# A change to a kernel

A Trainium2 kernel in raw Bass for eight cores. Each change is traced through the code before it is run; then its result is given, and at the end why.

## The inputs

From the reference program:

~~~python
D_MODEL = 1024
BATCH = 16
SEQ = 2048
DEPTH = 2
CHUNK = 64
N_A_LAYERS = DEPTH // 2
N_B_LAYERS = DEPTH - N_A_LAYERS
GMLP_BLOCK = 128
GMLP_WIDTH = D_MODEL
GMLP_GROUPS = 8
GMLP_GROUP_DIM = GMLP_WIDTH // GMLP_GROUPS
N_HEADS = 16
HEAD_DIM = D_MODEL // N_HEADS
LEFT_CHUNKS = 8
BAND = (LEFT_CHUNKS + 1) * CHUNK
PAD = LEFT_CHUNKS * CHUNK
REL_CLIP = 128
REL_SIZE = 2 * REL_CLIP + 1
D_FF = ((8 * D_MODEL // 3 + 127) // 128) * 128
CONV_WIDTH = 3
EPS = 1e-6
NEG_INF = -1e30
def setup_inputs(seed: int = 0) -> dict:
    key = jax.random.key(seed)
    ks = jax.random.split(key, 20)
    nrm = lambda k, shape, s: jax.random.normal(k, shape, jnp.float32) * s
    gain = lambda k, shape: 1.0 + nrm(k, shape, 0.02)
    HD = N_HEADS * HEAD_DIM
    return {
        "x": nrm(ks[0], (BATCH, SEQ, D_MODEL), 1.0),
        "a_norm_g": gain(ks[1], (N_A_LAYERS, D_MODEL)),
        "a_w_in": nrm(ks[2], (N_A_LAYERS, D_MODEL, 2 * GMLP_WIDTH), D_MODEL ** -0.5),
        "a_v_norm_g": gain(ks[3], (N_A_LAYERS, GMLP_WIDTH)),
        "a_w_s": nrm(ks[4], (N_A_LAYERS, GMLP_GROUPS, GMLP_BLOCK, GMLP_BLOCK), GMLP_BLOCK ** -0.5),
        "a_b_s": 1.0 + nrm(ks[5], (N_A_LAYERS, GMLP_GROUPS, GMLP_BLOCK), 0.01),
        "a_w_out": nrm(ks[6], (N_A_LAYERS, GMLP_WIDTH, D_MODEL), GMLP_WIDTH ** -0.5),
        "kv_norm_g": gain(ks[7], (D_MODEL,)),
        "w_kv": nrm(ks[8], (D_MODEL, 2 * HD), D_MODEL ** -0.5),
        "b_norm_g": gain(ks[9], (N_B_LAYERS, D_MODEL)),
        "b_w_q": nrm(ks[10], (N_B_LAYERS, D_MODEL, HD), D_MODEL ** -0.5),
        "b_rel_bias": nrm(ks[11], (N_B_LAYERS, N_HEADS, REL_SIZE), 0.5),
        "b_w_o": nrm(ks[12], (N_B_LAYERS, HD, D_MODEL), HD ** -0.5),
        "f_norm_g": gain(ks[13], (DEPTH, D_MODEL)),
        "f_w_in": nrm(ks[14], (DEPTH, D_MODEL, 2 * D_FF), D_MODEL ** -0.5),
        "f_conv_w": nrm(ks[15], (DEPTH, CONV_WIDTH, 2 * D_FF), CONV_WIDTH ** -0.5),
        "f_conv_b": nrm(ks[16], (DEPTH, 2 * D_FF), 0.01),
        "f_w_down": nrm(ks[17], (DEPTH, D_FF, D_MODEL), D_FF ** -0.5),
        "final_norm_g": gain(ks[18], (D_MODEL,)),
    }
~~~

## The kernel

This version passes the check below. Parts that the changes do not touch are left out, as marked.

~~~python
import numpy as np
from contextlib import ExitStack
import concourse.bass as bass
import concourse.mybir as mybir
from concourse.bass_utils import run_bass_kernel_spmd
F32 = mybir.dt.float32
BF16 = mybir.dt.bfloat16
AF = mybir.ActivationFunctionType
ALU = mybir.AluOpType
D = 1024
NTOK = 4096
SEQ = 2048
DFF = 2816
EPS = 1e-6
SB_BYTES = 212000
# ... lines 16 to 25 stand in the diff
        self.es = es
        self.big = es.enter_context(nc.sbuf_tensor("big", [128, SB_BYTES // 2], BF16))
        self.ps = es.enter_context(nc.psum_tensor("ps", [128, 4096], F32))
        self.psb = self.ps.bitcast(BF16)
        self.off = ZONE_C
# ... lines 31 to 36 stand in the diff
        self.g_q = self.const([8], F32)
        self.cb = self.const([16], F32)
        self.ncb = self.const([16], F32)
        self.row_gain = self.const([1024], F32)
        self.junk = self.const([1024], BF16)
        self.identf = self.at(ZONE_W + 21 * 4096, [128], F32)
        self.s_ident = self.sem("ident_step")
        self.s_ga = self.sem("a_gain_in")
        self.s_par = self.sem("params_in")
        self.s_scaled = self.sem("params_scaled")
    def sem(self, name):
        return self.es.enter_context(self.nc.semaphore(name))
    def sems(self, name, n):
        return [self.sem("%s%d" % (name, i)) for i in range(n)]
    def const(self, shape, dtype):
        start = self.off
        self.off += (int(np.prod(shape)) * (4 if dtype == F32 else 2) + 31) // 32 * 32
        assert self.off <= SB_BYTES, "SBUF overflow: %d" % self.off
        return self.at(start, shape, dtype)
    def at(self, start, shape, dtype):
        nbytes = int(np.prod(shape)) * (4 if dtype == F32 else 2)
        ap = self.big[:, start // 2: start // 2 + nbytes // 2]
        if dtype == F32:
            ap = ap.bitcast(F32)
        if len(shape) == 2:
            ap = ap.rearrange("p (a b) -> p a b", a=shape[0], b=shape[1])
        elif len(shape) == 3:
            ap = ap.rearrange("p (a b c) -> p a b c", a=shape[0], b=shape[1], c=shape[2])
        return ap
    def bank(self, b, n=512):
        return self.ps[:, b * 512: b * 512 + n]
    def bank_bf(self, b):
        return self.psb[:, b * 1024:(b + 1) * 1024].rearrange("p (k t) -> p k t", k=8, t=128)
    def unit(self, u):
        return self.ps[:, u * 1024:(u + 1) * 1024]
    def pe_transposes(self, e, src, bank):
        ins = None
        for k in range(8):
            ins = e.transpose(out=self.psb[:, bank * 1024 + k * 128: bank * 1024 + (k + 1) * 128],
                              in_=src[:, k * 128:(k + 1) * 128], identity=self.ident)
        return ins
    def dve_gain_copy(self, e, out, bank, gain):
        return e.tensor_tensor(out=out, in0=self.bank_bf(bank), in1=gain.unsqueeze(2).to_broadcast([128, 8, 128]),
                               op=ALU.mult)
    def pool_consts(self, e):
        e.memset(self.identf, 0.0).then_inc(self.s_ident, 1)
        e.wait_ge(self.s_ident, 1)
        e.affine_select(out=self.identf, in_=self.identf, pattern=[[-1, 128]], compare_op=ALU.not_equal,
                        fill=1.0, base=0, channel_multiplier=1).then_inc(self.s_ident, 1)
# ... lines 86 to 93 left out
    def sp_params(self, e, w):
        e.dma_start(out=self.g_a, in_=w["a_gcol"][:, :]).then_inc(self.s_ga, 16)
        for l in range(2):
            e.dma_start(out=self.g_f[l], in_=w["f_gcol%d" % l][:, :]).then_inc(self.s_par, 16)
            e.dma_start(out=self.cw[l].rearrange("p a b -> p (a b)"), in_=w["f_cw%d" % l][:, :]).then_inc(self.s_par, 16)
# ... lines 99 to 101 left out
class Power:
    def __init__(self, core, name):
        self.core = core
        self.st = core.const([4, 4], F32)
# ... lines 106 to 110 left out
    def pool_power(self, e, n):
        st = self.st[:, n % 4, :]
        e.wait_ge(self.summed, n + 1)
        e.tensor_scalar(out=st[:, 1:2], in0=st[:, 0:1], scalar1=1.0 / D, scalar2=EPS, op0=ALU.mult,
                        op1=ALU.add).then_inc(self.meaned, 1)
# ... lines 116 to 120 left out
class Rows:
    def __init__(self, core, h_d):
        self.core, self.h_d = core, h_d
        self.hn = [core.at(ZONE_X + 4096 * i, [1024], F32) for i in range(2)]
        self.hr = [core.at(ZONE_X + 8192 + 4096 * i, [1024], F32) for i in range(2)]
        self.xn = [core.at(ZONE_X + 16384 + 2048 * i, [1024], BF16) for i in range(4)]
        self.hnT_at = ZONE_X + 24576
# ... lines 128 to 133 left out
        self.s_hnT = core.sem("hnT")
# ... lines 135 to 162 left out
    def pe_transpose(self, e, m, bank):
        e.wait_ge(self.s_xn, m + 1)
        self.core.pe_transposes(e, self.xn[m % 4], bank).then_inc(self.s_T, 1)
    def pe_pair(self, e, ring, pair):
        u = ring.pe_wait(e, "T", pair)
        self.pe_transpose(e, 2 * pair, 2 * u)
        self.pe_transpose(e, 2 * pair + 1, 2 * u + 1)
class Ring:
# ... lines 171 to 173 left out
    def use(self, sem, value, *what):
        self.turn[what] = len(self.taken)
        self.taken.append((sem, value))
    def unit(self, *what):
        return self.turn[what] % 4
    def pe_wait(self, e, *what):
        r = self.turn[what]
        if r >= 4:
            e.wait_ge(*self.taken[r - 4])
        return r % 4
class PhaseA:
    NTL = NTOK // 256
    def __init__(self, core, rows, ring, w):
        self.core, self.rows, self.ring, self.w = core, rows, ring, w
        c = core
        self.Wu = c.at(ZONE_D, [8, 1024], BF16)
        self.Wv = c.at(ZONE_D + 16384, [8, 1024], BF16)
        self.Wo_a = c.at(ZONE_D + 32768, [6, 1024], BF16)
        self.v = [c.at(ZONE_G + 4096 * i, [1024], F32) for i in range(2)]
        self.prod = c.at(ZONE_G + 8192, [8, 256], BF16)
        self.wsT = c.at(ZONE_G + 12288, [8, 128], BF16)
        self.bsb = c.at(ZONE_G + 14336, [8, 128], F32)
        self.Wo_b = c.at(ZONE_G + 18432, [2, 1024], BF16)
        self.u = c.at(ZONE_G + 22528, [8, 256], F32)
        self.vn = [c.at(ZONE_G + 30720 + 2048 * i, [1024], BF16) for i in range(2)]
        self.hnT = c.at(rows.hnT_at, [8, 256], BF16)
        self.wsb = c.at(ZONE_W + 21 * 4096 + 2048, [8, 128], BF16)
# ... lines 201 to 211 left out
        self.s_V = c.sem("a_V")
# ... lines 213 to 219 left out
        ring.use(rows.s_hnT, 2, "T", 0)
        self.count_uv(0)
        ring.use(self.s_wsT, 1, "wsT")
        ring.use(rows.s_hnT, 4, "T", 1)
        for t in range(self.NTL):
            ring.use(self.s_prod, 2 * t + 1, "S", t, 0)
            ring.use(self.s_prod, 2 * t + 2, "S", t, 1)
            if t + 1 < self.NTL:
                self.count_uv(t + 1)
            ring.use(rows.s_hnT, 2 * (t + 2) + 2, "T", t + 2)
            ring.use(self.s_h, 2 * t + 1, "O", t, 0)
            ring.use(self.s_h, 2 * t + 2, "O", t, 1)
    def count_uv(self, t):
        self.ring.use(self.s_u, 2 * t + 1, "U", t, 0)
        self.ring.use(self.s_u, 2 * t + 2, "U", t, 1)
        self.ring.use(self.s_v, 2 * t + 1, "V", t, 0)
        self.ring.use(self.s_v, 2 * t + 2, "V", t, 1)
    def ps(self, *what):
        return self.core.unit(self.ring.unit(*what))
# ... lines 239 to 254 left out
    def pe_wsT(self, e):
        u = self.ring.pe_wait(e, "wsT")
        e.wait_ge(self.s_ws, 16)
        for g in range(8):
            ins = e.transpose(out=self.core.psb[:, u * 2048 + g * 128: u * 2048 + (g + 1) * 128],
                              in_=self.wsb[:, g, :], identity=self.core.ident)
        ins.then_inc(self.s_wsT_pe, 1)
    def pe_U(self, e, t):
        e.wait_ge(self.rows.s_hnT, 2 * t + 2)
        for s in range(2):
            u = self.ring.pe_wait(e, "U", t, s)
            if t == 0:
                e.wait_ge(self.s_wu[s], 16)
            for fl in range(4):
                f = 4 * s + fl
                out = self.core.ps[:, u * 1024 + fl * 256: u * 1024 + (fl + 1) * 256]
                for k in range(8):
                    ins = e.matmul(out, lhsT=self.Wu[:, k, f * 128:(f + 1) * 128], rhs=self.hnT[:, k, :],
                                   start=(k == 0), stop=(k == 7))
            ins.then_inc(self.s_U, 1)
    def pe_V(self, e, t):
        if t == 0:
            e.wait_ge(self.s_wv, 32)
        for b in range(2):
            u = self.ring.pe_wait(e, "V", t, b)
            for half in range(2):
                for k in range(8):
                    ins = e.matmul(self.core.bank(2 * u + half), lhsT=self.hnT[:, k, b * 128:(b + 1) * 128],
                                   rhs=self.Wv[:, k, half * 512:(half + 1) * 512], start=(k == 0), stop=(k == 7))
            ins.then_inc(self.s_V, 1)
    def pe_S(self, e, t):
# ... lines 286 to 288 left out
        for s in range(2):
            u = self.ring.pe_wait(e, "S", t, s)
            for gl in range(4):
                g = 4 * s + gl
                for b in range(2):
                    at = u * 1024 + gl * 256 + b * 128
                    ins = e.matmul(self.core.ps[:, at:at + 128], lhsT=self.vn[b][:, g * 128:(g + 1) * 128],
                                   rhs=self.wsT[:, g, :], start=True, stop=True)
            ins.then_inc(self.s_S, 1)
    def pe_O(self, e, t):
# ... lines 299 to 301 left out
        for b in range(2):
            u = self.ring.pe_wait(e, "O", t, b)
            for half in range(2):
                for k in range(8):
                    ins = e.matmul(self.core.bank(2 * u + half), lhsT=self.prod[:, k, b * 128:(b + 1) * 128],
                                   rhs=self.Wo(k)[:, half * 512:(half + 1) * 512], start=(k == 0), stop=(k == 7))
            ins.then_inc(self.s_O, 1)
# ... lines 309 to 322 left out
    def act_u(self, e, t, s):
# ... lines 324 to 326 left out
        e.activation(out=self.u[:, 4 * s:4 * s + 4, :].rearrange("p a b -> p (a b)"), in_=self.ps("U", t, s),
                     func=AF.Gelu_apprx_tanh).then_inc(self.s_u, 1)
    def act_v(self, e, t, b):
        m = 2 * t + b
        e.wait_ge(self.s_V, m + 1)
        if t >= 1:
            e.wait_ge(self.s_vn, m - 1)
        e.activation(out=self.v[b], in_=self.ps("V", t, b), func=AF.Gelu_apprx_tanh).then_inc(self.s_v, 1)
# ... lines 335 to 338 left out
    def dve(self, e, f0):
# ... lines 340 to 342 left out
        self.dve_hnT(e, 0)
        c.dve_scale_params(e)
        e.wait_ge(self.s_wsT_pe, 1)
        e.tensor_copy(out=self.wsT, in_=c.bank_bf(2 * self.ring.unit("wsT"))).then_inc(self.s_wsT, 1)
# ... lines 347 to 349 left out
        self.dve_vn(e, 0, 0)
        self.dve_hnT(e, 1)
        self.dve_vn(e, 0, 1)
        for t in range(self.NTL):
            self.dve_bias(e, t, 0)
            self.dve_bias(e, t, 1)
            self.dve_prod(e, t, 0)
            self.dve_prod(e, t, 1)
            if t + 1 < self.NTL:
                self.dve_vn(e, t + 1, 0)
# ... lines 360 to 369 stand in the diff
            self.dve_residual(e, t, 1)
    def dve_hnT(self, e, t):
        u = self.ring.unit("T", t)
        e.wait_ge(self.s_V, 2 * t)
        for b in range(2):
            e.wait_ge(self.rows.s_T, 2 * t + b + 1)
            self.core.dve_gain_copy(e, self.hnT[:, :, b * 128:(b + 1) * 128], 2 * u + b,
                                    self.core.g_a).then_inc(self.rows.s_hnT, 1)
    def dve_vn(self, e, t, b):
        m = 2 * t + b
# ... lines 380 to 382 left out
    def dve_bias(self, e, t, s):
        ps = self.ps("S", t, s).rearrange("p (g b i) -> p g b i", g=4, b=2, i=128)
        bias = self.bsb[:, 4 * s:4 * s + 4, :].unsqueeze(2).to_broadcast([128, 4, 2, 128])
        e.wait_ge(self.s_S, 2 * t + s + 1)
        e.tensor_tensor(out=ps, in0=ps, in1=bias, op=ALU.add).then_inc(self.s_Sb, 1)
    def dve_prod(self, e, t, s):
# ... lines 389 to 392 left out
        e.tensor_tensor(out=self.prod[:, 4 * s:4 * s + 4, :].rearrange("p a b -> p (a b)"),
                        in0=self.ps("S", t, s), in1=self.u[:, 4 * s:4 * s + 4, :].rearrange("p a b -> p (a b)"),
                        op=ALU.mult).then_inc(self.s_prod, 1)
    def dve_residual(self, e, t, b):
# ... lines 397 to 400 left out
        e.tensor_tensor(out=hr, in0=self.ps("O", t, b), in1=hr, op=ALU.add).then_inc(self.s_h, 1)
    def pool(self, e, f0):
# ... lines 403 to 421 left out
        for t in range(self.NTL):
            if 1 <= t <= 11:
# ... lines 424 to 426 left out
                f0.pool_win(e, 2 * t - 2)
                f0.pool_win(e, 2 * t - 1)
            self.rows.power.pool_power(e, 2 * (t + 2))
            self.rows.power.pool_power(e, 2 * (t + 2) + 1)
            if t + 1 < self.NTL:
                self.vnorm.pool_power(e, 2 * (t + 1))
                self.vnorm.pool_power(e, 2 * (t + 1) + 1)
        e.wait_ge(self.s_U, 2 * self.NTL)
        for q in range(0, 4):
            f0.pool_wd(e, q)
        e.wait_ge(self.s_V, 2 * self.NTL)
# ... lines 438 to 443 stand in the diff
        rows, w = self.rows, self.w
        rows.sp_norm(e, 0)
        rows.sp_norm(e, 1)
        self.core.sp_params(e, w)
        e.dma_start(out=self.gvb, in_=w["a_v_norm_g"].partition_broadcast(128)).then_inc(self.s_row, 16)
        e.dma_start(out=self.bsb.rearrange("p a b -> p (a b)"),
                    in_=w["a_b_s"][0].partition_broadcast(128)).then_inc(self.s_row, 16)
        rows.sp_norm(e, 2)
        rows.sp_norm(e, 3)
        rows.sp_norm(e, 4)
# ... lines 454 to 463 left out
class PhaseF:
    TT = 512
    NTL = NTOK // 512
    SQUARE_AT = {3: 0, 8: 1, 13: 2, 18: 3}
    SCALE_AT = {5: 0, 10: 1, 15: 2, 20: 3}
    WD_PIECES = 11
    def __init__(self, core, rows, w, l):
        self.core, self.rows, self.w, self.l = core, rows, w, l
        self.final = l == 1
        self.base = (32, 96)[l]
        c = core
        n = "f%d_" % l
        TT, NTL = self.TT, self.NTL
        if l == 0:
            at = [ZONE_W + 4096 * q for q in range(22)]
# ... lines 479 to 500 stand in the diff
        self.s_s0 = c.sem(n + "tap0")
        self.s_silu = c.sem(n + "silu")
        self.s_prod = c.sem(n + "prod")
        self.s_D = c.sem(n + "D")
        self.s_res = c.sem(n + "residual")
        self.s_fin = c.sem(n + "final") if self.final else None
        self.s_gfb = c.sem(n + "final_gain_in") if self.final else None
        if l == 0:
            self.win_first = {0: (self.s_win[0], 16 * 22)}
        else:
            self.win_first = {0: (self.s_win[0], 16 * 5), 4: (self.s_win[1], 16 * 4), 8: (self.s_win[2], 16 * 4),
                              12: (self.s_win[3], 16 * 4), 16: (self.s_win[4], 16 * 6)}
    def count(self, ring):
# ... lines 514 to 521 stand in the diff
                    pair = self.pair_ahead(t, b)
                    ring.use(self.rows.s_hnT, 2 * pair + 2, "T", pair)
    def pair_ahead(self, t, b):
        pair = self.base // 2 + 2 * (t + 1) + b
        if b < 2 and t + 1 < self.NTL or b == 0 and not self.final:
            return pair
        return None
    def up_weight(self, j, half, k):
        p = self.piece[2 * (j // 2) + half]
        if p is None:
            return self.split[j % 2][:, k, :]
# ... lines 533 to 542 stand in the diff
                self.pe_up(e, t, j)
            for b in range(4):
                self.pe_down(e, t, b)
                if self.pair_ahead(t, b) is not None:
# ... lines 547 to 563 stand in the diff
        if t == 0 and b == 0:
            e.wait_ge(self.s_wd, 16 * self.WD_PIECES)
        if b == 0:
            e.wait_ge(self.s_prod, 22 * t + 20)
        for k in range(22):
            if b == 0 and k == 20:
                e.wait_ge(self.s_prod, 22 * (t + 1))
            for half in range(2):
                ins = e.matmul(self.core.bank(2 * u + half), lhsT=self.gated[:, k, b * 128:(b + 1) * 128],
                               rhs=self.Wd[:, k, half * 512:(half + 1) * 512], start=(k == 0), stop=(k == 21))
        ins.then_inc(self.s_D, 1)
    def act(self, e, acc_free):
        e.wait_ge(self.core.s_par, 16 * 7)
        e.wait_ge(*acc_free)
        for t in range(self.NTL):
            for j in range(22):
# ... lines 580 to 583 left out
                m = self.base + 4 * (t + 1)
                if j in self.SQUARE_AT and (t + 1 < self.NTL or not self.final):
                    self.rows.act_square(e, m + self.SQUARE_AT[j])
                if j in self.SCALE_AT and (t + 1 < self.NTL or not self.final):
                    self.rows.act_scale(e, m + self.SCALE_AT[j])
            self.act_silu(e, t, 21)
            if self.final:
                for b in range(4):
                    m = 4 * t + b
                    e.wait_ge(self.s_res, m + 1)
                    if m >= 1:
                        e.wait_ge(self.fnorm.summed, m)
                    self.fnorm.act_square(e, m, self.rows.hr[m % 2], self.core.junk)
# ... lines 597 to 612 stand in the diff
            for j in range(22):
                self.dve_taps(e, t, j, 0)
# ... lines 615 to 626 stand in the diff
                    attention.dve_hnT(e, 0, 1, 2 * u + 1, (self.s_up, 44 * self.NTL))
                if self.final and b >= 1:
# ... lines 629 to 661 stand in the diff
        h = self.rows.hr[m % 2]
        e.wait_ge(self.rows.s_hr[m % 2], 16 * (m // 2 + 1))
        e.wait_ge(self.s_D, 4 * t + b + 1)
        e.tensor_tensor(out=h, in0=self.ps("D", t, b), in1=h, op=ALU.add).then_inc(self.s_res, 1)
    def dve_final(self, e, t, b):
        m = 4 * t + b
        h = self.rows.hr[m % 2]
        if m == 0:
            e.wait_ge(self.s_gfb, 16)
        e.wait_ge(self.fnorm.ready, m + 1)
        e.scalar_tensor_tensor(out=h, in0=h, scalar=self.fnorm.value(m), in1=self.gfb, op0=ALU.mult,
                               op1=ALU.mult).then_inc(self.s_fin, 1)
    def pool(self, e, gated_free, attention):
        e.wait_ge(*gated_free)
# ... lines 676 to 681 stand in the diff
                    self.rows.power.pool_power(e, m + self.SQUARE_AT[j])
                if t + 1 == self.NTL and not self.final and j >= 4 and j % 4 == 0 and j <= 16:
                    attention.pool_weight(e, j // 4 - 1, (self.s_up, 44 * t + 2 * j))
            self.pool_prod(e, t, 21)
# ... lines 686 to 691 stand in the diff
        src = self.w["f_w_in%d" % self.l][:, col:col + 256].rearrange("(k p) n -> p k n", p=128)
        group = min((q + 3) // 4 - 1, 4) if self.final and q > 4 else 0
        if self.piece[q] is not None:
            e.dma_start(out=self.piece[q], in_=src).then_inc(self.s_win[group], 16)
        else:
            for part in range(2):
                e.dma_start(out=self.split[part], in_=src[:, :, part * 128:(part + 1) * 128]).then_inc(
                    self.s_win[group], 16)
    def pool_wd(self, e, q):
        e.dma_start(out=self.Wd[:, 2 * q:2 * q + 2, :],
                    in_=self.w["f_w_down%d" % self.l][256 * q:256 * (q + 1), :].rearrange(
                        "(a p) n -> p a n", a=2, p=128)).then_inc(self.s_wd, 16)
    def pool_prod(self, e, t, j):
        n = t * 22 + j
# ... lines 706 to 712 stand in the diff
        for t in range(self.NTL):
            m = self.base + 4 * t
            ahead = t + 1 < self.NTL or not self.final
            if ahead:
                rows.sp_norm(e, m + 4)
                rows.sp_norm(e, m + 5)
            rows.sp_residual(e, m)
            rows.sp_residual(e, m + 1)
            if ahead:
                rows.sp_norm(e, m + 6)
                rows.sp_norm(e, m + 7)
            if t + 1 == self.NTL and not self.final:
                attention.sp_bias(e, (self.s_up, 44 * t + 40))
# ... lines 726 to 730 left out
class PhaseB:
    NTL = NTOK // 256
    PER_SEQ = SEQ // 256
# ... lines 734 to 738 left out
    SPARE = {3: ("OT", 0), 4: ("OT", 1), 6: ("T", 0), 7: ("T", 1)}
    SECOND = [("T", 0), ("T", 1)]
    TAIL = [("OT", 0), ("OT", 1), ("wo", 0), ("wo", 1), ("wo", 2), ("wo", 3)]
    AHEAD = {"K": 1, "Q": 1, "V": 1, "T": 2, "OT": -1, "wo": -1}
# ... lines 743 to 745 left out
    def __init__(self, core, rows, ring, w, f0):
        self.core, self.rows, self.w, self.f0 = core, rows, w, f0
        c = core
        self.W = [c.at(ZONE_W + 16384 * i, [8, 1024], BF16) for i in range(4)]
        self.Wk, self.Wq, self.Wv, self.Wo = self.W
        self.KT = c.at(ZONE_W + 65536, [8, 1024], BF16)
        self.btile = c.at(ZONE_W + 65536, [16, 2, 128], F32)
        self.E = c.at(ZONE_W + 81920, [16, 2, 128], BF16)
        self.V = c.at(ZONE_D, [8, 16, 66], BF16)
        self.Qz = [c.at(ZONE_D + 16896 + 8192 * i, [8, 512], BF16) for i in range(2)]
        self.PT = [c.at(ZONE_D + 33280 + 5120 * i, [2560], BF16) for i in range(2)]
        self.O_sb = [c.at(ZONE_G + 22528 + 4096 * i, [2, 1024], BF16) for i in range(2)]
        self.OT = c.at(ZONE_G + 30720, [8, 256], BF16)
        self.hnT_kv = c.at(rows.hnT_at, [8, 256], BF16)
        self.hnT_q = c.at(rows.hnT_at + 4096, [8, 256], BF16)
        self.rc = [c.const([4], F32) for _ in range(2)]
# ... lines 762 to 768 left out
        self.s_pV = c.sem("b_pV")
# ... lines 770 to 772 left out
        self.s_V = c.sem("b_V")
# ... lines 774 to 788 left out
        self.before = {u: ring.taken[n - 1 - (n - 1 - u) % 4] for u in range(4)}
# ... lines 790 to 805 left out
        for t in range(self.NTL):
            for p in self.SPARE:
                if self.spare(t, p) is not None:
# ... lines 809 to 815 left out
    def in_range(self, name, tt):
        return 0 <= tt < self.NTL + (2 if name == "T" else 0)
    def taken_out(self, name, tt, q):
        return {"T": (self.rows.s_hnT, self.BASE + 2 * tt + q + 1), "K": (self.s_K, 4 * tt + q + 1),
                "Q": (self.s_Q_act, 2 * tt + q + 1) if q < 2 else (self.s_Q_dve, 2 * tt + q - 1),
                "V": (self.s_V, 4 * tt + q + 1), "OT": (self.s_OT, 2 * tt + q + 1),
# ... lines 822 to 852 left out
    def masks_before(self, t):
        return 8 * sum(1 for m in self.masked if m < t)
    def pe(self, e):
# ... lines 856 to 858 left out
        for t in range(self.NTL):
            for p in range(8):
# ... lines 861 to 864 left out
                if self.spare(t, p) is not None:
# ... lines 866 to 871 left out
    def pe_beside(self, e, work, t):
        for name, q in work:
# ... lines 874 to 879 left out
            if name in ("T", "OT"):
# ... lines 881 to 884 left out
            if name == "Q":
                e.wait_ge(self.rows.s_hnT, self.BASE + 2 * tt + 2)
                self.pe_cols(e, b, self.Wq, self.hnT_q, q).then_inc(self.s_pQ, 1)
            if name == "V":
                self.pe_rows(e, b, self.hnT_kv, self.Wv, q).then_inc(self.s_pV, 1)
# ... lines 890 to 892 left out
    def pe_transpose(self, e, name, tt, q, bank):
        if name == "T":
            self.rows.pe_transpose(e, self.BASE + 2 * tt + q, bank)
        else:
            e.wait_ge(self.s_O, 8 * (tt + 1))
            self.core.pe_transposes(e, self.O_sb[tt % 2][:, q, :], bank).then_inc(self.s_pOT, 1)
    def pe_cols(self, e, b, W, src, q):
        for prl in range(2):
            pr = 2 * q + prl
            for k in range(8):
                ins = e.matmul(self.core.bank(b)[:, prl * 256:(prl + 1) * 256], lhsT=W[:, k, pr * 128:(pr + 1) * 128],
                               rhs=src[:, k, :], start=(k == 0), stop=(k == 7))
        return ins
    def pe_rows(self, e, b, src, W, q):
        blk, half = q // 2, q % 2
        for k in range(8):
            ins = e.matmul(self.core.bank(b), lhsT=src[:, k, blk * 128:(blk + 1) * 128],
                           rhs=W[:, k, half * 512:(half + 1) * 512], start=(k == 0), stop=(k == 7))
        return ins
    def pe_score(self, e, t, p, g):
# ... lines 913 to 927 left out
        base = self.score_at(n)
        Q = self.Qz[t % 2][:, p, :]
        Qb = Q.rearrange("p (a b) -> p a b", a=2, b=256)
        for r, place in self.blocks(t, g):
            K = self.KT[:, p, self.key_rows(t, r)]
            if g < 2:
                ins = e.matmul(self.core.ps[:, base + place * 512: base + (place + 1) * 512], lhsT=K, rhs=Q,
                               start=True, stop=True)
            else:
                b = 1 if r == 1 else 0
                out = self.core.ps[:, base + place * 256: base + (place + 1) * 256].rearrange(
                    "p (a b) -> p a b", a=2, b=128)
                ins = e.matmul(out, lhsT=K, rhs=Qb[:, :, b * 128:(b + 1) * 128], start=True, stop=True)
        ins.then_inc(self.s_S, 1)
    def pe_pv(self, e, n):
        t, p = n // 8, n % 8
        PT = self.PT[n % 2]
        i = t % self.PER_SEQ
        if p == 0:
            e.wait_ge(self.s_V, 4 * t + 4)
# ... lines 948 to 955 left out
        for b in range(2):
            keys = [r for r in ((0, -1, -2, -3, -4), (1, 0, -1, -2, -3))[b] if 2 * i + r >= 0]
            for odd in range(2):
                at = self.pv_at(n) + (2 * b + odd) * 66
                for r in keys:
# ... lines 961 to 966 left out
                    ins = e.matmul(self.core.ps[:, at:at + 65], lhsT=PT[:, col:col + 128],
                                   rhs=self.V[:, (2 * t + r) % 8, 2 * p + odd, 0:65],
                                   start=(r == keys[0]), stop=(r == keys[-1]))
        ins.then_inc(self.s_pv, 1)
    def act_E(self, e):
        e.wait_ge(self.core.s_scaled, 2)
        e.wait_ge(self.s_btile, 16)
        e.wait_ge(self.f0.s_up, 44 * self.f0.NTL)
# ... lines 975 to 994 left out
    def q_parts(self, t, q):
        src = self.core.bank(self.bank_of("Q", t, q)).rearrange("p (a b) -> p a b", a=2, b=256)
        dst = self.Qz[t % 2][:, 2 * q:2 * q + 2, :].rearrange("p a (o b) -> p a o b", o=2, b=256)
        return [(dst[64 * o:64 * o + 64, :, o, :], src[64 * o:64 * o + 64]) for o in range(2)]
    def act_Q(self, e, t, q):
        e.wait_ge(self.s_pQ, 4 * t + q + 1)
        if t < 2 and q == 0:
            e.wait_ge(self.f0.s_D, 4 * self.f0.NTL)
        for dst, src in self.q_parts(t, q):
            ins = e.activation(out=dst, in_=src, func=AF.Copy)
        ins.then_inc(self.s_Q_act, 1)
    def act_exp(self, e, t, p, g):
# ... lines 1007 to 1010 left out
        base = self.score_at(n)
        places = [place for _, place in self.blocks(t, g)]
# ... lines 1013 to 1017 left out
        e.activation(out=self.PT[pair % 2][:, g * 1024 + a: g * 1024 + z], in_=self.core.ps[:, base + a: base + z],
                     func=AF.Exp).then_inc(self.s_exp, 1)
    def dve(self, e, f1):
        for key in self.BESIDE:
            self.dve_beside(e, self.BESIDE[key], -1, f1)
        self.dve_beside(e, self.SECOND, -1, f1)
        for t in range(self.NTL):
            for p in range(8):
                self.dve_mul(e, t, p, 0)
                self.dve_beside(e, self.BESIDE[p, 0], t, f1)
                if self.spare(t, p) is not None:
                    self.dve_transposed(e, *self.spare(t, p), self.spare_bank(t, p), f1)
                self.dve_mul(e, t, p, 2)
                self.dve_beside(e, self.BESIDE[p, 1], t, f1)
# ... lines 1032 to 1034 left out
        self.dve_beside(e, self.TAIL, self.NTL, f1)
    def dve_hnT(self, e, tt, q, bank, free):
        cols = slice(q * 128, (q + 1) * 128)
        e.wait_ge(*free)
        e.wait_ge(self.rows.s_T, self.BASE + 2 * tt + q + 1)
        if tt == 0 and q == 0:
            e.wait_ge(self.core.s_scaled, 2)
        self.core.dve_gain_copy(e, self.hnT_kv[:, :, cols], bank, self.core.g_kv).then_inc(self.s_hkv, 1)
        self.core.dve_gain_copy(e, self.hnT_q[:, :, cols], bank, self.core.g_q).then_inc(self.rows.s_hnT, 1)
    def dve_beside(self, e, work, t, f1):
        c = self.core
        for name, q in work:
# ... lines 1047 to 1050 left out
            if name in ("T", "OT"):
                self.dve_transposed(e, name, tt, q, b, f1)
            if name == "K":
# ... lines 1054 to 1057 left out
                e.tensor_copy(out=self.KT[:, 2 * q:2 * q + 2, n * 128:n * 128 + 256],
                              in_=c.bank(b).rearrange("p (a b) -> p a b", a=2, b=256)).then_inc(self.s_K, 1)
            if name == "Q" and q >= 2:
                e.wait_ge(self.s_pQ, 4 * tt + q + 1)
                if tt < 2 and q == 2:
                    e.wait_ge(self.f0.s_D, 4 * self.f0.NTL)
                for dst, src in self.q_parts(tt, q):
                    ins = e.tensor_copy(out=dst, in_=src)
                ins.then_inc(self.s_Q_dve, 1)
            if name == "V":
                blk, half = (2 * tt + q // 2) % 8, q % 2
                e.wait_ge(self.s_pV, 4 * tt + q + 1)
                e.tensor_copy(out=self.V[:, blk, 8 * half:8 * half + 8, 0:64],
                              in_=c.bank(b).rearrange("p (a b) -> p a b", a=8, b=64)).then_inc(self.s_V, 1)
            if name == "wo":
                m = self.BASE + 2 * tt + q // 2
                h = self.rows.hr[m % 2][:, (q % 2) * 512:(q % 2 + 1) * 512]
                e.wait_ge(self.rows.s_hr[m % 2], 16 * (m // 2 + 1))
                e.wait_ge(self.s_wo, 4 * tt + q + 1)
                e.tensor_tensor(out=h, in0=c.bank(b), in1=h, op=ALU.add).then_inc(self.s_h, 1)
    def dve_transposed(self, e, name, tt, q, bank, f1):
        if name == "OT":
            e.wait_ge(self.s_pOT, 2 * tt + q + 1)
            e.tensor_copy(out=self.OT[:, :, q * 128:(q + 1) * 128], in_=self.core.bank_bf(bank)).then_inc(self.s_OT, 1)
# ... lines 1082 to 1090 stand in the diff
        if t == 0 and p == 0 and g == 0:
            e.wait_ge(self.s_E, 17)
        e.wait_ge(self.s_exp, self.score[t, p, g] + 1)
        if g == 0:
            near = PT[:, 0:512]
            e.tensor_tensor(out=near, in0=near, in1=E.rearrange("p a o b -> p (a o b)"), op=ALU.mult)
            if t % self.PER_SEQ >= 1:
                far = PT[:, 512:1024].rearrange("p (a b) -> p a b", a=2, b=256)[:, :, 0:128]
                e.tensor_tensor(out=far, in0=far, in1=E[:, :, 1, :], op=ALU.mult)
        else:
            own = PT[:, 2048:2304].rearrange("p (a b) -> p a b", a=2, b=128)
            e.tensor_tensor(out=own, in0=own, in1=E[:, :, 0, :], op=ALU.mult).then_inc(self.s_P, 1)
    def dve_normalize(self, e, n):
        t, p = n // 8, n % 8
        pO = self.core.ps[:, self.pv_at(n):self.pv_at(n) + 264].rearrange("p (a b) -> p a b", a=4, b=66)
# ... lines 1106 to 1117 left out
    def pool_weight(self, e, i, free):
        src = (self.w["w_kv"][:, 0:1024], self.w["b_w_q"], self.w["w_kv"][:, 1024:2048], self.w["b_w_o"])[i]
        e.wait_ge(*free)
# ... lines 1121 to 1123 left out
    def pool(self, e, f1):
        e.wait_ge(self.f0.s_D, 4 * self.f0.NTL)
# ... lines 1126 to 1135 left out
        for q in range(5):
            f1.pool_win(e, q)
        for t in range(self.NTL):
            for p in range(8):
# ... lines 1140 to 1143 left out
                if t == self.NTL - 2 and p == 3:
                    e.wait_ge(self.s_pK, 4 * self.NTL)
                    for q in range(5, 9):
                        f1.pool_win(e, q)
                if t == self.NTL - 2 and p == 5:
                    e.wait_ge(self.s_pQ, 4 * self.NTL)
                    for q in range(9, 13):
                        f1.pool_win(e, q)
                if t == self.NTL - 2 and p == 7:
                    e.wait_ge(self.s_pV, 4 * self.NTL)
                    for q in range(13, 17):
                        f1.pool_win(e, q)
# ... lines 1156 to 1161 stand in the diff
            f1.pool_wd(e, q)
    def pool_mask(self, e, t, p):
        PT = self.PT[(8 * t + p) % 2]
        e.wait_ge(self.s_exp, self.score[t, p, 1] + 1)
        e.memset(PT[0:64, 1536:2048].rearrange("p (a b) -> p a b", a=2, b=256)[:, :, 192:256], 0.0)
        e.wait_ge(self.s_exp, self.score[t, p, 2] + 1)
        e.memset(PT[0:64, 2304:2560].rearrange("p (a b) -> p a b", a=2, b=128)[:, :, 64:128],
                 0.0).then_inc(self.s_mask, 1)
    def sp_bias(self, e, free):
        e.wait_ge(*free)
        e.dma_start(out=self.btile.rearrange("p a b c -> p (a b c)"), in_=self.w["btile"][:, :]).then_inc(self.s_btile, 16)
    def sp(self, e, f1):
        rows = self.rows
        e.dma_start(out=f1.gfb, in_=self.w["final_g"].partition_broadcast(128)).then_inc(f1.s_gfb, 16)
# ... lines 1176 to 1198 left out
def build_program():
    nc = bass.Bass("TRN2", target_bir_lowering=False)
    with ExitStack() as es:
# ... lines 1202 to 1207 left out
        core = Core(nc, es)
        rows = Rows(core, [hin_d] + mid + [hout_d])
        ring = Ring([])
        a = PhaseA(core, rows, ring, w)
        f0 = PhaseF(core, rows, w, 0)
        f0.count(ring)
        b = PhaseB(core, rows, ring, w, f0)
        f1 = PhaseF(core, rows, w, 1)
        f1.count(Ring(b.units_after()))
        with nc.Block() as block:
            @block.tensor
            def _(e):
                a.pe(e)
                f0.pe(e)
                b.pe(e)
                f1.pe(e)
            @block.scalar
            def _(e):
                a.act(e)
                f0.act(e, (a.s_prod, 2 * a.NTL))
                b.act_E(e)
                b.act(e)
                f1.act(e, (b.s_wo, 4 * b.NTL))
            @block.vector
            def _(e):
                a.dve(e, f0)
                f0.dve(e, b)
                b.dve(e, f1)
                f1.dve(e, b)
            @block.gpsimd
            def _(e):
                a.pool(e, f0)
                f0.pool(e, (a.s_O, 2 * a.NTL), b)
                b.pool(e, f1)
                f1.pool(e, (b.s_P, 8 * b.NTL), b)
            @block.sync
            def _(e):
                a.sp(e)
                f0.sp(e, b)
                b.sp(e, f1)
                f1.sp(e, b)
# ... lines 1249 to 1251 left out
def host_layout(inputs):
    f = lambda a: np.ascontiguousarray(np.asarray(a, dtype=np.float32))
    gcol = lambda g: f(np.asarray(g).reshape(8, 128).T)
    W = {}
# ... lines 1256 to 1285 left out
def kernel(**inputs):
    x = np.ascontiguousarray(np.asarray(inputs["x"], dtype=np.float32))
    W = host_layout(inputs)
# ... lines 1289 to 1291 left out
    for c in range(N_CORES):
        m = {"hin": np.ascontiguousarray(x[2 * c:2 * c + 2].reshape(NTOK, D))}
        for n, _ in INPUTS:
# ... lines 1295 to 1298 left out
    out = np.stack([hc.reshape(2, SEQ, D) for hc in h], axis=0).reshape(16, SEQ, D)
    return out.astype(np.float32)
~~~

## The check

Each version is built for the chip and then run in the instruction-level simulator with its race detector on. The run must end, and the outputs must be finite and agree with the reference within bounds. A version can fail by a data race, a semaphore race, a deadlock, NaN or inf, wrong values, a read of memory that it has not written, or a refusal by the build. The simulator fills memory that was never written with NaN and refuses most reads of bytes that still belong to an earlier tile.

## Change 1, to the kernel above

~~~diff
--- before.py
+++ after.py
@@ -16,10 +16,10 @@
 N_CORES = 8
 NB = NTOK // 128
 ZONE_W = 0
-ZONE_X = ZONE_W + 22 * 4096
-ZONE_D = ZONE_X + 6 * 4096 + 8256
+ZONE_X = ZONE_W + 22 * 4096 + 64
+ZONE_D = ZONE_X + 6 * 4096 + 8192
 ZONE_G = ZONE_D + 45056
-ZONE_C = ZONE_G + 34816
+ZONE_C = ZONE_G + 34816 + 64
 class Core:
     def __init__(self, nc, es):
         self.nc = nc
@@ -31,6 +31,7 @@
         self.ident = self.const([128], BF16)
         self.neghalf = self.const([2], F32)
         self.cw = [self.const([44, 4], F32) for _ in range(2)]
+        self.carry = self.const([22, 2, 2], F32)
         self.g_a = self.const([8], F32)
         self.g_f = [self.const([8], F32) for _ in range(2)]
         self.g_kv = self.const([8], F32)
@@ -360,10 +361,9 @@
             if t + 2 < self.NTL:
                 self.dve_hnT(e, t + 2)
             elif t + 2 == self.NTL:
-                f0.dve_halo(e, 0, (self.s_V, 2 * self.NTL))
-                f0.dve_hnT(e, 0, 0, self.ring.unit("T", t + 2))
+                f0.dve_hnT(e, 0, 0, self.ring.unit("T", t + 2), (self.s_V, 2 * self.NTL))
             else:
-                f0.dve_hnT(e, 0, 1, self.ring.unit("T", t + 2))
+                f0.dve_hnT(e, 0, 1, self.ring.unit("T", t + 2), (self.s_V, 2 * self.NTL))
             if t + 1 < self.NTL:
                 self.dve_vn(e, t + 1, 1)
             self.dve_residual(e, t, 0)
@@ -438,6 +438,7 @@
         for q in range(4, 8):
             f0.pool_wd(e, q)
         e.wait_ge(self.s_O, 2 * self.NTL)
+        f0.pool_zero(e)
         for q in range(8, 11):
             f0.pool_wd(e, q)
     def sp(self, e):
@@ -479,22 +480,24 @@
             gated, acc = ZONE_G, ZONE_G + 22528
         else:
             at = ([ZONE_G + 4096 * q for q in range(5)] + [ZONE_W + 4096 * q for q in range(12)]
-                  + [ZONE_G + 22528 + 4096 * q for q in range(3)] + [ZONE_W + 15 * 4096, None])
-            gated, acc = ZONE_W + 16 * 4096, ZONE_W + 12 * 4096
+                  + [ZONE_G + 22528 + 4096 * q for q in range(3)] + [ZONE_W + 15 * 4096 + 64, None])
+            gated, acc = ZONE_W + 16 * 4096 + 64, ZONE_W + 12 * 4096
         self.piece = [None if a is None else c.at(a, [8, 256], BF16) for a in at]
-        self.split = [c.at(ZONE_G + 20480, [8, 128], BF16), c.at(ZONE_W + 88064, [8, 128], BF16)] if l == 1 else None
+        self.split = [c.at(ZONE_G + 20480, [8, 128], BF16), c.at(ZONE_W + 88064 + 64, [8, 128], BF16)] if l == 1 else None
         self.Wd = c.at(ZONE_D, [22, 1024], BF16)
         self.gated = c.at(gated, [22, TT], BF16)
-        self.accU = [c.at(acc + 2048 * i, [TT], F32) for i in range(3)]
-        self.accG = [c.at(acc + 6144 + 2048 * i, [TT], F32) for i in range(3)]
-        self.hnT = c.at(rows.hnT_at, [8, TT + 2], BF16)
+        self.acc = [c.at(acc + 2 * 4 * (TT + 2) * i, [2, TT + 2], F32) for i in range(3)]
+        self.carry = c.carry
+        self.hnT = c.at(rows.hnT_at, [8, TT], BF16)
         self.cw = c.cw[l]
         self.gain = c.g_f[l]
         self.gfb = c.row_gain
         self.fnorm = Power(c, n + "fnorm") if self.final else None
         self.s_win = c.sems(n + "win_in", 5 if self.final else 1)
         self.s_wd = c.sem(n + "wd_in")
-        self.s_halo = c.sem(n + "halo")
+        self.s_tails = c.sem(n + "tails_zeroed")
+        self.s_kept = c.sem(n + "tail_kept")
+        self.s_carried = c.sem(n + "tail_added")
         self.s_up = c.sem(n + "up")
         self.s_ident = c.sem(n + "ident")
         self.s_s1 = c.sem(n + "tap1")
@@ -514,8 +517,7 @@
         self.ring = ring
         for t in range(self.NTL):
             for j in range(22):
-                ring.use(self.s_s0, 2 * (22 * t + j) + 1, self.l, "up", t, j, 0)
-                ring.use(self.s_s0, 2 * (22 * t + j) + 2, self.l, "up", t, j, 1)
+                ring.use(self.s_s0, 2 * (22 * t + j) + 2, self.l, "up", t, j)
             for b in range(4):
                 ring.use(self.s_res, 4 * t + b + 1, self.l, "D", t, b)
                 if self.pair_ahead(t, b) is not None:
@@ -533,10 +535,14 @@
         return p[:, k, (j % 2) * 128:(j % 2 + 1) * 128]
     def ps(self, *what):
         return self.core.unit(self.ring.unit(self.l, *what))
-    def shifted(self, t, j, half, shift):
-        return self.ps("up", t, j, half).rearrange("p (a b) -> p a b", a=2, b=512)[:, :, shift:shift + 256]
-    def halves(self, acc):
-        return acc.rearrange("p (a b) -> p a b", a=2, b=256)
+    def up_bank(self, t, j, half):
+        return self.core.bank(2 * self.ring.unit(self.l, "up", t, j) + half)
+    def starts(self, t):
+        return t % (SEQ // self.TT) == 0
+    def carries(self, t, j):
+        return 22 * sum(1 for s in range(t) if not self.starts(s)) + (0 if self.starts(t) else j + 1)
+    def keeps(self, t, j):
+        return 22 * sum(1 for s in range(t) if not self.starts(s + 1)) + j + 1
     def pe(self, e):
         for t in range(self.NTL):
             for j in range(22):
@@ -547,17 +553,14 @@
                     self.rows.pe_pair(e, self.ring, self.pair_ahead(t, b))
     def pe_up(self, e, t, j):
         if j == 0:
-            e.wait_ge(self.s_halo, t + 1)
             e.wait_ge(self.rows.s_hnT, self.base + 4 * (t + 1))
         if t == 0 and j in self.win_first:
             e.wait_ge(*self.win_first[j])
+        u = self.ring.pe_wait(e, self.l, "up", t, j)
         for half in range(2):
-            u = self.ring.pe_wait(e, self.l, "up", t, j, half)
-            for blk in range(2):
-                out = self.core.bank(2 * u + blk, 258)
-                for k in range(8):
-                    ins = e.matmul(out, lhsT=self.up_weight(j, half, k), rhs=self.hnT[:, k, blk * 256:blk * 256 + 258],
-                                   start=(k == 0), stop=(k == 7))
+            for k in range(8):
+                ins = e.matmul(self.core.bank(2 * u + half), lhsT=self.up_weight(j, half, k), rhs=self.hnT[:, k, :],
+                               start=(k == 0), stop=(k == 7))
             ins.then_inc(self.s_up, 1)
     def pe_down(self, e, t, b):
         u = self.ring.pe_wait(e, self.l, "D", t, b)
@@ -597,16 +600,18 @@
     def act_ident(self, e, t, j, half):
         n = t * 22 + j
         f = 22 * half + j
-        acc = (self.accU, self.accG)[half][n % 3]
         e.wait_ge(self.s_up, 2 * n + half + 1)
         if half == 0 and n >= 3:
             e.wait_ge(self.s_prod, n - 2)
-        e.activation(out=self.halves(acc), in_=self.shifted(t, j, half, 2), func=AF.Identity,
+        e.activation(out=self.acc[n % 3][:, half, 0:512], in_=self.up_bank(t, j, half), func=AF.Identity,
                      scale=self.cw[:, f, 2:3], bias=self.cw[:, f, 3:4]).then_inc(self.s_ident, 1)
     def act_silu(self, e, t, j):
         n = t * 22 + j
-        acc = self.accG[n % 3]
-        e.wait_ge(self.s_s0, 2 * n + 2)
+        acc = self.acc[n % 3][:, 1, 0:512]
+        if self.starts(t):
+            e.wait_ge(self.s_s0, 2 * n + 2)
+        else:
+            e.wait_ge(self.s_carried, self.carries(t, j))
         e.activation(out=acc, in_=acc, func=AF.Silu).then_inc(self.s_silu, 1)
     def dve(self, e, attention):
         for t in range(self.NTL):
@@ -615,12 +620,10 @@
                 self.dve_taps(e, t, j, 1)
                 if self.final and t >= 1 and j == 0:
                     self.dve_final(e, t - 1, 3)
-            if t + 1 < self.NTL:
-                self.dve_halo(e, t + 1)
             for b in range(4):
                 self.dve_residual(e, t, b)
                 if b < 2 and t + 1 < self.NTL:
-                    self.dve_hnT(e, t + 1, b, self.ring.unit("T", self.pair_ahead(t, b)))
+                    self.dve_hnT(e, t + 1, b, self.ring.unit("T", self.pair_ahead(t, b)), (self.s_up, 44 * (t + 1)))
                 elif b == 0 and not self.final:
                     u = self.ring.unit("T", self.pair_ahead(t, b))
                     attention.dve_hnT(e, 0, 0, 2 * u, (self.s_up, 44 * self.NTL))
@@ -629,33 +632,26 @@
                     self.dve_final(e, t, b - 1)
         if self.final:
             self.dve_final(e, self.NTL - 1, 3)
-    def dve_halo(self, e, t, free=None):
-        if free is not None:
-            e.wait_ge(*free)
-        if t >= 1:
-            e.wait_ge(self.s_up, 44 * t)
-        if t % (SEQ // self.TT) == 0:
-            e.memset(self.hnT[:, :, 0:2], 0.0).then_inc(self.s_halo, 1)
-        else:
-            e.wait_ge(self.rows.s_hnT, self.base + 4 * t)
-            e.tensor_copy(out=self.hnT[:, :, 0:2], in_=self.hnT[:, :, self.TT:self.TT + 2]).then_inc(self.s_halo, 1)
-    def dve_hnT(self, e, t, p, u):
+    def dve_hnT(self, e, t, p, u, free):
         for sub in range(2):
-            self.dve_hnT_block(e, t, 2 * p + sub, 2 * u + sub)
-    def dve_hnT_block(self, e, t, b, bank):
-        e.wait_ge(self.s_halo, t + 1)
+            self.dve_hnT_block(e, t, 2 * p + sub, 2 * u + sub, free)
+    def dve_hnT_block(self, e, t, b, bank, free):
+        e.wait_ge(*free)
         e.wait_ge(self.rows.s_T, self.base + 4 * t + b + 1)
-        self.core.dve_gain_copy(e, self.hnT[:, :, 2 + b * 128: 2 + (b + 1) * 128], bank,
+        self.core.dve_gain_copy(e, self.hnT[:, :, b * 128:(b + 1) * 128], bank,
                                 self.gain).then_inc(self.rows.s_hnT, 1)
     def dve_taps(self, e, t, j, half):
         n = t * 22 + j
         f = 22 * half + j
-        acc = self.halves((self.accU, self.accG)[half][n % 3])
+        acc = self.acc[n % 3][:, half, :]
+        bank = self.up_bank(t, j, half)
+        if n == 0 and half == 0:
+            e.wait_ge(self.s_tails, 1)
         e.wait_ge(self.s_ident, 2 * n + half + 1)
-        e.scalar_tensor_tensor(out=acc, in0=self.shifted(t, j, half, 1), scalar=self.cw[:, f, 1:2], in1=acc,
+        e.scalar_tensor_tensor(out=acc[:, 1:513], in0=bank, scalar=self.cw[:, f, 1:2], in1=acc[:, 1:513],
                                op0=ALU.mult, op1=ALU.add).then_inc(self.s_s1, 1)
         e.wait_ge(self.s_s1, 2 * n + half + 1)
-        e.scalar_tensor_tensor(out=acc, in0=self.shifted(t, j, half, 0), scalar=self.cw[:, f, 0:1], in1=acc,
+        e.scalar_tensor_tensor(out=acc[:, 2:514], in0=bank, scalar=self.cw[:, f, 0:1], in1=acc[:, 2:514],
                                op0=ALU.mult, op1=ALU.add).then_inc(self.s_s0, 1)
     def dve_residual(self, e, t, b):
         m = self.base + 4 * t + b
@@ -676,6 +672,7 @@
         for t in range(self.NTL):
             m = self.base + 4 * (t + 1)
             for j in range(22):
+                self.pool_tail(e, t, j)
                 if j >= 1:
                     self.pool_prod(e, t, j - 1)
                 if j in self.SQUARE_AT and (t + 1 < self.NTL or not self.final):
@@ -686,6 +683,22 @@
             if self.final:
                 for b in range(4):
                     self.fnorm.pool_power(e, 4 * t + b)
+    def pool_zero(self, e):
+        for acc in self.acc:
+            ins = e.memset(acc[:, :, 512:514], 0.0)
+        ins.then_inc(self.s_tails, 1)
+    def pool_tail(self, e, t, j):
+        n = t * 22 + j
+        acc = self.acc[n % 3]
+        tail = acc[:, :, 512:514]
+        e.wait_ge(self.s_s0, 2 * n + 2)
+        if not self.starts(t):
+            e.wait_ge(self.s_kept, self.keeps(t - 1, j))
+            e.tensor_tensor(out=acc[:, :, 0:2], in0=acc[:, :, 0:2], in1=self.carry[:, j, :, :],
+                            op=ALU.add).then_inc(self.s_carried, 1)
+        if t + 1 < self.NTL and not self.starts(t + 1):
+            e.tensor_copy(out=self.carry[:, j, :, :], in_=tail).then_inc(self.s_kept, 1)
+        e.memset(tail, 0.0)
     def pool_win(self, e, q):
         i, half = q // 2, q % 2
         col = half * DFF + 256 * i
@@ -706,7 +719,7 @@
         e.wait_ge(self.s_silu, n + 1)
         if t >= 1 and j == 0:
             e.wait_ge(self.s_D, 4 * t)
-        e.tensor_tensor(out=self.gated[:, j, :], in0=self.accG[n % 3], in1=self.accU[n % 3],
+        e.tensor_tensor(out=self.gated[:, j, :], in0=self.acc[n % 3][:, 1, 0:512], in1=self.acc[n % 3][:, 0, 0:512],
                         op=ALU.mult).then_inc(self.s_prod, 1)
     def sp(self, e, attention):
         rows = self.rows
@@ -1082,9 +1095,7 @@
         elif tt < self.NTL:
             self.dve_hnT(e, tt, q, bank, (self.s_pV, 4 * tt))
         else:
-            if tt == self.NTL and q == 0:
-                f1.dve_halo(e, 0, (self.s_pV, 4 * self.NTL))
-            f1.dve_hnT_block(e, 0, 2 * (tt - self.NTL) + q, bank)
+            f1.dve_hnT_block(e, 0, 2 * (tt - self.NTL) + q, bank, (self.s_pV, 4 * self.NTL))
     def dve_mul(self, e, t, p, g):
         PT = self.PT[(8 * t + p) % 2]
         E = self.E[:, 2 * p:2 * p + 2, :, :]
@@ -1156,6 +1167,7 @@
         e.wait_ge(self.s_pv, 8 * self.NTL)
         e.wait_ge(self.s_P, 8 * self.NTL)
         e.wait_ge(self.s_wo, 4 * self.NTL)
+        f1.pool_zero(e)
         for q in range(17, 22):
             f1.pool_win(e, q)
         for q in range(f1.WD_PIECES):
~~~

### Trace

1. The hunks in order.
- Zones: ZONE_X moves up 64 bytes, ZONE_D stays, ZONE_C moves up 64.
- `self.carry`, a new constant [22, 2, 2] F32.
- `PhaseA.dve`: `f0.dve_halo` goes; `f0.dve_hnT` takes `(self.s_V, 2 * self.NTL)`.
- `PhaseA.pool` and `PhaseB.pool`: `pool_zero` is added.
- `PhaseF.__init__`: `acc`, three tiles [2, 514] F32; hnT [8, 512]; offsets +64; `s_halo` is replaced by `s_tails`, `s_kept`, `s_carried`.
- `count`, `pe_up`: one ring unit per j, one bank per half.
- `act_ident`, `act_silu`, `dve_taps`, `pool_prod`: new operands and waits.
- `dve_halo` is removed, `dve_hnT_block` takes `free`; `pool_tail` is new.

2. Addresses. ZONE_X = 90112 + 64 = 90176. ZONE_D = 90176 + 24576 + 8192 = 122944, as before. ZONE_G = 168000, ZONE_C = 202880. hnT is 8·512·2 = 8192 bytes from ZONE_X + 24576 and ends at ZONE_D exactly.
For l = 0, each acc is 2·514·4 = 4112 bytes; three from ZONE_G + 22528 end at +34864, below +34880. gated ends at +22528.
For l = 1, acc runs 49152 to 61488; piece 20 starts at 61504 and ends at 65600; gated 65600 to 88128; split[1] 88128 to 90176 = ZONE_X. No overlap.

3. Space. Printed constants: ident 256, neghalf 32, cw 1408, carry 352, g_a 32, g_f 64, g_kv 32, g_q 32, cb 64, ncb 64, row_gain 4096, junk 2048: 8480. From 202880 that is 211360. Three `Power` tiles of 64 and `rc` of 64 give 211616 against 212000. Lines 106 to 110 and some constructor lines are left out; a further constant above 384 bytes would fail the assert, but none is printed.

4. Arithmetic. ident writes columns 0 to 511 with tap 2 and bias; the next ops add tap 1·u[i] at i+1 and tap 0·u[i] at i+2. Column 512 ends as w1·u511 + w0·u510, column 513 as w0·u511. These are the contributions owed to columns 0 and 1 of the next tile, where `pool_tail` adds them. At t = 0 and t = 4 (`SEQ // self.TT` = 4) nothing is added, which is the zero padding. At t = 3 and 7 nothing is kept. Values agree.

5. Who writes column 512 before the first read? `pool_zero` clears three tails, and its last memset increments `s_tails`; DVE waits for 1 at n = 0. The Trainium skill says each Q7 core takes its share of an instruction after finishing the previous one, and completion needs all eight cores, so the third memset's completion covers the first two.
Is the memory free? In phase A it follows `e.wait_ge(self.s_O, 2 * self.NTL)`: u and vn have been consumed, since O needs prod and prod needs S. In phase B it follows the wait on `s_wo`, so Wo is no longer read. It closes.

6. Reuse of an acc tile at n + 3. The memset of tail n has no increment. ident n+3 waits `s_prod` ≥ n + 1, and `pool_prod` of n is issued after `pool_tail` n (the loop does tail j, then prod j−1; prod 21 follows the loop). Same Pool completion argument as step 5; DVE then waits on `s_ident`. So DVE reads zero at columns 512 and 513 on every reuse. This also orders Pool's reads before ACT overwrites columns 0 to 511.

7. Counts. `s_kept` rises at t = 0, 1, 2, 4, 5, 6. At t = 1, j = 0: keeps(0, 0) = 1, already 22. At t = 5, j = 3: keeps(4, 3) = 66 + 4 = 70, and t = 4 brought it to 88. `s_carried` rises at t = 1, 2, 3, 5, 6, 7; carries(5, 3) = 66 + 4 = 70, the 70th increment. Last: carries(7, 21) = 110 + 22 = 132, the final value. Each semaphore is raised by Pool alone, in order.

8. Does silu meet Pool? At t = 1 it waits for `s_carried`, which follows `s_s0`. At t = 0 it waits for `s_s0`, and Pool then touches only 512:514, while silu uses 0:512. prod waits for `s_silu`, which carries the completed add on both halves.

9. Neighbours on Pool: the add reads carry[j] and the copy overwrites it at t = 1; the copy reads the tail and the memset overwrites it. No wait stands between. These are write-after-read on identical partitions, so one core does both, and it starts the second after finishing its share of the first. The hazard that the Trainium skill warns of, a core reading partitions that another core has just written, does not arise. The read of carry at the next t does wait on `s_kept`. The removed code did wait on `s_halo` between a DVE copy and the overwrite of its source, so a stricter reading by the detector remains a residual doubt.

10. PSUM. One up takes banks 2u and 2u+1, with 512 fp32 each, the bank limit. It is released at `s_s0` 2n + 2, after both halves. PE may fill 2u+1 while ACT reads 2u: different banks. DVE follows ACT through `s_ident`. Use order in `count` still follows PE order; removing 176 entries, a multiple of 4, leaves later units of the first ring where they were.

11. hnT without the halo. PE waits `s_hnT` ≥ base + 4(t+1), all four blocks. Block t+1 waits `s_up` ≥ 44(t+1), and `s_up` still rises twice per j, so the unchanged waits 44t + 2j hold. For t = 0 the waits are `s_V` 32 and `s_pV` 4·NTL, the values that the removed calls used. It closes.

12. Deadlock? tail n needs taps n, ident n and prod n−3; prod n−3 is issued one iteration after its own tail, before tail n. silu n−1 needs tail n−1 only. At j = 0, prod (t−1, 21) is already issued. Lines 580 to 583, the ACT inner order, are left out; silu of j−1 beside ident j fits. At n = 0 of f1, `s_tails` comes in `b.pool`, which waits on attention work that precedes f1 on every engine. No cycle.

13. After f0, O_sb and OT reuse the acc bytes. The last tail memset precedes prod 175, which PE awaits before the last down matmuls; DVE's last residual waits on `s_D`. Closed.

14. Operands: `scalar_tensor_tensor` has one PSUM input; Pool ops touch only SBUF; carry[:, j] and the tail are both [128, 2, 2]; out and in1 cover identical bytes. Legal.

15. No fault was found. The riskiest new access is the signal-less tail memset, closed by `e.wait_ge(self.s_prod, n - 2)` with Pool's order; next is the unwaited copy-then-memset. Space left is thin but fits in what is printed. The forecast is a pass, with a data race the chief alternative.

Verdict before the run: it passes the check (chance of passing: 71 in 100).

### Result

The version failed with a data race.

~~~text
RaceCondition: Single-core race (core 0)
WRITE(big) without proper synchronization with prior op READ(big) which is Pool instruction #187, but this WRITE is only synchronized with Pool instructions through #183.
Prior Instruction I-31110 :  PL TensorCopy out=[dt.float32@big_set+51144:[[53000, 128], [1, 4]]] in=[dt.float32@big_set+48144:[[53000, 128], [514, 2], [1, 2]]]  update:S[f0_tail_kept]++1
Current Instruction I-31111 :  PL Memset out=[dt.float32@big_set+48144:[[53000, 128], [514, 2], [1, 2]]] mode=Const constant=0 
~~~

## Trying a fix

The message names the two neighbours that step 9 cleared. Prior instruction #187 copies the tail at big_set+48144 into carry at +51144; in bytes these are 192576, column 512 of acc 0, and 204576, carry for j = 0. So t = 0, j = 0. `e.memset(tail, 0.0)`, I-31111, then overwrites the copy's source, and nothing orders it after the copy: Pool's waits reach Pool only through #183. Issue order on Pool is not accepted as completion, even on identical partitions. The line that set it off is that memset. The same slip stands one pair earlier: at t = 1, 2, 5, 6 the copy overwrites the carry that the add just read. Each needs a wait on the count its predecessor already raises: `s_kept` at keeps(t, j), `s_carried` at carries(t, j).

~~~diff
--- before.py
+++ after.py
@@ -698,5 +698,8 @@
                             op=ALU.add).then_inc(self.s_carried, 1)
         if t + 1 < self.NTL and not self.starts(t + 1):
+            if not self.starts(t):
+                e.wait_ge(self.s_carried, self.carries(t, j))
             e.tensor_copy(out=self.carry[:, j, :, :], in_=tail).then_inc(self.s_kept, 1)
+            e.wait_ge(self.s_kept, self.keeps(t, j))
         e.memset(tail, 0.0)
     def pool_win(self, e, q):
~~~

Both waits name the increment of the instruction just issued on Pool: keeps(0, 0) = 1, keeps(1, 0) = 23, carries(1, 0) = 1, carries(5, 0) = 67. Neither can deadlock. Where nothing is kept, the memset follows only the DVE accesses that `s_s0` covers. At t = 4 the copy follows the t = 3 add through `s_silu`. The memset reaches later DVE reads through `s_prod` and `s_ident`. No space is added. The remaining risk is a later hidden race or a left-out line. Chance of passing: 87 in 100.

The patched version passed the check.

The pass confirms that waits on the predecessor's own count satisfy the detector, without a deadlock; the patched version was not run on a chip. The patch cures the reported fault. The `s_carried` wait closes the same pattern over carry, but no run tested that line alone. Given up is any overlap of the add with the copy, or of the copy with the memset. The whole change stays, and no further printed place needs mending.

## Why change 1 failed

The deciding rule comes from the message: Pool's queue order does not order a write after an earlier read. The version before the change prints no such Pool pair: the halo copy ran on DVE, and the overwrite of its source waited for `s_halo`. On a chip, both operands cover all 128 partitions from the same start, so each core reads and clears its own 16; whether the memset could harm the copy there is unclear.

The trace in hindsight. Step 9 went wrong. It named both pairs and closed them with "so one core does both, and it starts the second after finishing its share of the first". That takes a statement about when cores start as permission to omit a semaphore, without asking what the detector accepts. The printed code pointed the other way. `pool_consts` puts `e.wait_ge(self.s_ident, 1)` between two Pool instructions on the same bytes, there before a read of bytes just written. The removed wait on `s_halo` stood before a write over bytes just read, which is the case here. Step 9 noticed it, yet left it as a residual doubt.

Steps 5 and 6 let a later Pool increment cover an earlier memset. The patched version keeps that form: in `pool_zero` only the last memset increments, and the tail memset still has no increment of its own. Those conclusions hold for the check. What differs is who waits: there another engine waits on a later Pool count, while here no wait stood between the two Pool instructions. Step 15 should have ranked the unwaited copy-then-memset first.

To carry over. When a change adds two neighbouring Pool instructions where the second overwrites what the first reads, or reads what the first writes, look for a wait between them that covers the first one's completion. Its own increment is the direct one to wait on; same partitions and same queue did not satisfy the race detector here.
